# A change to a kernel

A Trainium2 kernel in raw Bass for eight cores. Each change is traced through the code before it is run; then its result is given, and at the end why.

## The inputs

From the reference program:

~~~python
D_MODEL = 1024
BATCH = 16
SEQ = 2048
DEPTH = 1
HEAD_DIM = 64
NSA_HEADS = 8
NSA_KV_GROUPS = 2
NSA_Q_PER_GROUP = NSA_HEADS // NSA_KV_GROUPS
CMP_BLOCK = 32
CMP_STRIDE = 16
CMP_HIDDEN = 128
SLC_BLOCK = 64
SLC_TOPK = 8
WINDOW = 512
FOX_HEADS = 8
Q_BLOCK = 128
D_FF = 2816
N_BUCKETS = 32
MAX_DISTANCE = 128
RMS_EPS = 1e-6
NEG_INF = -1.0e30
FORCE_BONUS = 1.0e4
NSA_W = NSA_HEADS * HEAD_DIM
NSA_KV_W = NSA_KV_GROUPS * HEAD_DIM
FOX_W = FOX_HEADS * HEAD_DIM
IN_SPLITS = (NSA_W, NSA_KV_W, NSA_KV_W, NSA_KV_W, NSA_KV_W, NSA_KV_W, NSA_KV_W, 3 * NSA_HEADS,
             FOX_W, FOX_W, FOX_W, FOX_HEADS, 2 * D_MODEL)
D_IN = sum(IN_SPLITS)
def setup_inputs(seed: int = 0) -> dict:
    key = jax.random.key(seed)
    ks = jax.random.split(key, 24)
    f32 = jnp.float32
    L = DEPTH
    def nrm(k, shape, fan_in):
        return jax.random.normal(k, shape, f32) * (fan_in ** -0.5)
    def gain(k, shape):
        return 1.0 + 0.1 * jax.random.normal(k, shape, f32)
    return {
        'x': jax.random.normal(ks[0], (BATCH, SEQ, D_MODEL), f32),
        'ffn1_norm': gain(ks[1], (L, D_MODEL)),
        'ffn1_w_up': nrm(ks[2], (L, D_MODEL, 2 * D_FF), D_MODEL),
        'ffn1_w_down': nrm(ks[3], (L, D_FF, D_MODEL), D_FF),
        'mix_norm': gain(ks[4], (L, D_MODEL)),
        'w_in': nrm(ks[5], (L, D_MODEL, D_IN), D_MODEL),
        'b_forget': jax.random.uniform(ks[6], (L, FOX_HEADS), f32, 1.0, 5.0),
        'nsa_q_gain': gain(ks[7], (L, HEAD_DIM)),
        'nsa_k_gain': gain(ks[8], (L, 3, HEAD_DIM)),
        'fox_q_gain': gain(ks[9], (L, HEAD_DIM)),
        'fox_k_gain': gain(ks[10], (L, HEAD_DIM)),
        'cmp_pos_k': 0.1 * jax.random.normal(ks[11], (L, CMP_BLOCK, HEAD_DIM), f32),
        'cmp_pos_v': 0.1 * jax.random.normal(ks[12], (L, CMP_BLOCK, HEAD_DIM), f32),
        'cmp_k_w1': nrm(ks[13], (L, CMP_BLOCK * HEAD_DIM, CMP_HIDDEN), CMP_BLOCK * HEAD_DIM),
        'cmp_k_w2': nrm(ks[14], (L, CMP_HIDDEN, HEAD_DIM), CMP_HIDDEN),
        'cmp_v_w1': nrm(ks[15], (L, CMP_BLOCK * HEAD_DIM, CMP_HIDDEN), CMP_BLOCK * HEAD_DIM),
        'cmp_v_w2': nrm(ks[16], (L, CMP_HIDDEN, HEAD_DIM), CMP_HIDDEN),
        'w_o_nsa': nrm(ks[17], (L, NSA_W, D_MODEL), NSA_W),
        'w_o_fox': nrm(ks[18], (L, FOX_W, D_MODEL), FOX_W),
        'w_out': nrm(ks[19], (L, D_MODEL, D_MODEL), D_MODEL),
        'ffn2_norm': gain(ks[20], (L, D_MODEL)),
        'ffn2_w_up': nrm(ks[21], (L, D_MODEL, 2 * D_FF), D_MODEL),
        'ffn2_w_down': nrm(ks[22], (L, D_FF, D_MODEL), D_FF),
        'rel_bias_table': 0.5 * jax.random.normal(ks[23], (N_BUCKETS, NSA_HEADS), f32),
    }
~~~

## The kernel

This version passes the check below. Parts that the changes do not touch are left out, as marked.

~~~python
import itertools
import math
from contextlib import ExitStack
import numpy as np
import ml_dtypes
import concourse.bass as bass
import concourse.mybir as mybir
from concourse.bass_utils import run_bass_kernel_spmd
F32 = mybir.dt.float32
BF16 = mybir.dt.bfloat16
AF = mybir.ActivationFunctionType
ALU = mybir.AluOpType
AX = mybir.AxisListType
S = 2048
D = 1024
DFF = 2816
NCH = 22
NEG = -30000.0
DIN = 4896
CB_ID, CB_BO, CB_E, CB_MASK, CB_OV, CB_SELC, CB_ONES, NCB = 0, 128, 256, 2304, 4352, 4384, 6432, 6560
CF_ID, CF_BONUS, CF_OH, CF_FAR, CF_ONES33, NCF = 0, 128, 640, 1024, 1152, 1280
PK_G1, PK_GM, PK_G2, PK_GQN, PK_GKC, PK_GKS, PK_GKW, PK_GQF, PK_GKF, PK_BF, PK_TAB, PK_POSK, PK_POSV, NPK = \
# ... lines 23 to 29 left out
def _host_consts():
    cb = np.zeros((128, NCB), np.float32)
# ... lines 32 to 34 left out
    for j in range(16):
        for kl in range(128):
            cb[2 * j + kl // 64, CB_E + j * 128 + kl] = 1.0
    for m in range(4):
        qc = np.arange(512)
        cb[:, CB_MASK + m * 512:CB_MASK + (m + 1) * 512] = np.where(qc[None, :] >= 128 * m + p[:, None], 0.0, NEG)
    ci = np.arange(127)[:, None] * 16
# ... lines 42 to 48 stand in the diff
            elif cp < -9:
                cb[16, CB_SELC + i * 128 + c] = 1.0
            else:
                cb[17, CB_SELC + i * 128 + c] = 1.0
    cb[:, CB_ONES:CB_ONES + 128] = 1.0
# ... lines 54 to 70 left out
def _pack_params(inp):
    pk = np.zeros((128, NPK), np.float32)
# ... lines 73 to 75 left out
    pk[:, PK_GQN] = np.tile(inp["nsa_q_gain"][0], 2)
    pk[:, PK_GKC] = np.tile(inp["nsa_k_gain"][0, 0], 2)
    pk[:, PK_GKS] = np.tile(inp["nsa_k_gain"][0, 1], 2)
    pk[:, PK_GKW] = np.tile(inp["nsa_k_gain"][0, 2], 2)
    pk[:, PK_GQF] = np.tile(inp["fox_q_gain"][0], 2)
    pk[:, PK_GKF] = np.tile(inp["fox_k_gain"][0], 2)
# ... lines 82 to 92 left out
    def at(self, k):
        return self.base + max(k, 0)
    def close(self, k):
        self.base += k
        self.n = 0
def build_nc(nseq=2):
    nc = bass.Bass("TRN2", target_bir_lowering=False)
    def din(name, shape, dt=F32):
        return nc.dram_tensor(name, list(shape), dt, kind="ExternalInput").ap()
    def dscr(name, shape, dt=BF16):
        return nc.dram_tensor(name, list(shape), dt, kind="Internal").ap()
# ... lines 104 to 113 left out
    cb_d = din("cb", [128, NCB], BF16)
# ... lines 115 to 128 left out
    aug_s = dscr("augs", [2, 6, 8, S], BF16)
    root = ExitStack()
    def sem(name):
        return Sem(root.enter_context(nc.semaphore(name)))
    serial = itertools.count()
# ... lines 134 to 140 stand in the diff
        cf = sb(root, "cf", [128, NCF], F32)
        pk = sb(root, "pk", [128, NPK], F32)
        sm = sb(root, "sm", [128, 8], F32)
        Tb = {(nm, g): sb(root, "%s_g%d" % (nm, g), [128, 512]) for nm in ("T0", "T128", "Tfar") for g in range(2)}
        Gext = [sb(root, "Gext%d" % g, [18, 512]) for g in range(2)]
        ident = cb[:, CB_ID:CB_ID + 128]
        identf = cf[:, CF_ID:CF_ID + 128]
# ... lines 148 to 150 left out
        def setup_stage():
            st = ExitStack()
            with st:
# ... lines 154 to 174 left out
                blocks = [(w_in_d, D, 0, 2848, segs_a), (w_in_d, D, 2848, 4896, [(2848, 2048, winG_s, 0)])]
# ... lines 176 to 246 left out
                            dve.tensor_copy(Tb["Tfar", g][:, :].rearrange("p (r q) -> p r q", r=4), tst2[:, :].unsqueeze(1).to_broadcast([128, 4, 128]))
# ... lines 248 to 282 left out
        def ffn_stage(f, b, src_d, dst_d, uT):
# ... lines 284 to 492 left out
            for s in s_stg:
                s.close(16 * 11 if first else 0)
            for s in (s_cg, s_cu, s_cd):
                s.close(11 if first else 0)
            s_wdst.close(16 * 11 if first else 0)
            for s in (s_pg, s_pu, s_sg, s_h):
                s.close(4 * NCH)
# ... lines 500 to 505 stand in the diff
            st = ExitStack()
# ... lines 507 to 527 stand in the diff
                    def _(pe):
                        pe.wait_ge(s_wA.h, s_wA.at(16))
                        m = 0
                        for tb in range(4):
                            for ci, (kind, r, col) in enumerate(kinds):
                                n = tb * 8 + ci
                                pe.wait_ge(s_prjf.h, s_prjf.at(n - 1))
# ... lines 535 to 548 left out
                    def _(act):
                        m = 0
                        for tb in range(4):
                            for ci, (kind, r, col) in enumerate(kinds):
                                n = tb * 8 + ci
                                act.wait_ge(s_prj.h, s_prj.at(n + 1))
                                if ci < 6:
                                    act.activation(T["sq"][m % 2][:, :], ps[ci % 2][:, :], AF.Square).then_inc(s_nsq.h, 1)
                                    act.wait_ge(s_nmm.h, s_nmm.at(m + 1))
                                    if m >= 2:
                                        act.wait_ge(s_prjf.h, s_prjf.at(8 * ((m - 2) // 6) + (m - 2) % 6 + 1))
                                    act.activation(T["rs"][m % 2][:, :], ps[7][:, :], AF.Ln, scale=1.0 / 64, bias=epsb).then_inc(s_nln.h, 1)
                                    act.wait_ge(s_nln.h, s_nln.at(m + 1))
# ... lines 562 to 570 stand in the diff
                            pb = ps[2 + tt % 2]
                            act.activation(T["Vs"][:, tt, :, 0:64], pb[:, 0:128].rearrange("p (g d) -> p g d", g=2), AF.Copy)
                            act.activation(T["Vw"][:, tt, :, 0:64], pb[:, 128:256].rearrange("p (g d) -> p g d", g=2), AF.Copy)
                            act.activation(T["gn"][:, tt, :], pb[:, 256:280], AF.Sigmoid).then_inc(s_tokf.h, 1)
                    @block.vector
                    def _(dve):
                        m = 0
                        for tb in range(4):
# ... lines 579 to 594 stand in the diff
                s.close(24)
            s_tokm.close(16)
# ... lines 597 to 599 left out
        s_kcm, s_vcm, s_vc1, s_kn = sem("kc_mm"), sem("vc_mm"), sem("vc_ones"), sem("kc_norm")
        def compress_stage(T):
            st = ExitStack()
            with st:
# ... lines 604 to 610 left out
                sq, rs = T["sq"][0], T["rs"][0]
                with nc.Block() as block:
# ... lines 613 to 619 left out
                        sp.dma_start(out=w2k[:, 64:128], in_=cw2_s[0]).then_inc(s_w2.h, 16)
                        sp.dma_start(out=w2v[:, :], in_=cw2_s[1]).then_inc(s_w2.h, 16)
# ... lines 622 to 637 stand in the diff
                        pe.wait_ge(s_pos.h, s_pos.at(2))
                        for kv in range(2):
# ... lines 640 to 659 left out
                    def _(act):
                        for kv in range(2):
                            act.wait_ge(s_hbm.h, s_hbm.at(kv + 1))
                            act.activation(hb[kv][:, :], ps[0][:, 0:1], AF.Copy).then_inc(s_hb.h, 1)
                            act.wait_ge(s_hb.h, s_hb.at(kv + 1))
                            for g in range(2):
                                act.wait_ge(s_cm.h, s_cm.at(kv * 2 + g + 1))
# ... lines 667 to 673 stand in the diff
                        act.wait_ge(s_kn.h, s_kn.at(2))
                        act.activation(rs[:, 0:127], ps[7][:, 0:127], AF.Ln, scale=1.0 / 64, bias=epsb).then_inc(s_kn.h, 1)
                        act.wait_ge(s_kn.h, s_kn.at(3))
                        act.activation(rs[:, 0:127], rs[:, 0:127], AF.Exp, scale=-0.5).then_inc(s_kn.h, 1)
# ... lines 678 to 683 left out
            s_cm.close(4)
# ... lines 685 to 890 stand in the diff
            st = ExitStack()
            with st:
                wf = sb(st, "wf", [128, 8, 8])
                ee = sb(st, "ee", [8, S], F32)
                cumn = sb(st, "cumn", [8, S], F32)
# ... lines 896 to 899 left out
                with nc.Block() as block:
# ... lines 901 to 924 left out
                    def _(act):
                        for tb in range(4):
                            act.wait_ge(s_fm.h, s_fm.at(tb + 1))
                            act.activation(ee[:, tb * 512:(tb + 1) * 512], ps[4][0:8, :], AF.Exp, scale=-1.0, bias=sm[0:8, 4:5]).then_inc(s_fe.h, 1)
# ... lines 929 to 932 left out
                        def done(inst):
                            s_ch.n += 1
                            inst.then_inc(s_ch.h, 1)
                            dve.wait_ge(s_ch.h, s_ch.at(s_ch.n))
# ... lines 937 to 1018 left out
                            dve.scalar_tensor_tensor(dst, ps[n % 2][0:64, :], gain, T["rs"][n % 2][0:64, :], ALU.mult, ALU.mult).then_inc(s_nout.h, 1)
# ... lines 1020 to 1030 left out
        def fox_attention_stage(T, oT):
            st = ExitStack()
            with st:
# ... lines 1034 to 1037 left out
                with nc.Block() as block:
                    @block.tensor
                    def _(pe):
                        def scores(t, I, h, j):
                            pe.wait_ge(s_E.h, s_E.at(t - 2))
                            q = pe.matmul(ps[t % 3][:, :], T["KTf"][:, h, j * 128:(j + 1) * 128], T["QTf"][:, h, I * 512:(I + 1) * 512],
                                          start=True, stop=(j < 4 * I))
                            if j >= 4 * I:
                                m = j - 4 * I
                                q = pe.matmul(ps[t % 3][:, :], ident, cb[:, CB_MASK + m * 512:CB_MASK + (m + 1) * 512], start=False, stop=True)
                            q.then_inc(s_S.h, 1)
                        def values(t, I, h, j):
                            oi = I * 8 + h
                            ob = ps[3 + oi % 3]
                            pe.wait_ge(s_E.h, s_E.at(t + 1))
                            if j == 0:
                                pe.wait_ge(s_Of.h, s_Of.at(oi - 2))
                                pe.matmul(ob[:, 0:260], cb[0:1, CB_E + 128:CB_E + 256], cb[0:1, CB_E + 128:CB_E + 128 + 260], start=True, stop=False)
                            for a in range(max(0, j - 4 * I), 4):
                                q = pe.matmul(ob[:, a * 65:(a + 1) * 65], Pt[t % 3][:, a * 128:(a + 1) * 128], T["Vf"][:, j, h, 0:65],
                                              start=False, stop=(j == 4 * I + 3))
                            q.then_inc(s_PV.h, 1)
                        for I in range(4):
# ... lines 1061 to 1067 left out
                            for a in range(4):
                                pe.wait_ge(s_oT.h, s_oT.at(4 * I + a))
                                pb6 = psb(6)[:, 0:512].rearrange("p (c t) -> p c t", c=4)
                                for c in range(4):
                                    q = pe.transpose(pb6[:, c, :], oftok[:, a, c * 128:(c + 1) * 128], ident)
                                q.then_inc(s_otp.h, 1)
                    @block.scalar
                    def _(act):
# ... lines 1076 to 1082 stand in the diff
                            s_ch.n += 1
                            inst.then_inc(s_ch.h, 1)
                            dve.wait_ge(s_ch.h, s_ch.at(s_ch.n))
                        for I in range(4):
                            dve.wait_ge(s_otp.h, s_otp.at(4 * I))
                            for h in range(8):
                                oi = I * 8 + h
                                Ov = ps[3 + oi % 3][:, 0:260].rearrange("p (r d) -> p r d", r=4)
                                den = Ov[:, :, 64:65].rearrange("p r d -> p (r d)")
                                rc = rcf[h % 2]
                                dve.wait_ge(s_PV.h, s_PV.at(starts[I] + (h + 1) * (4 * I + 4)))
# ... lines 1094 to 1097 left out
                                dve.sem_inc(s_Of.h, 1)
                                dve.sem_inc(s_ofh.h, 1)
                            for a in range(4):
                                tt = 4 * I + a
                                dve.wait_ge(s_otp.h, s_otp.at(tt + 1))
                                pb6 = psb(6)[:, 0:512].rearrange("p (c t) -> p c t", c=4)
                                dve.tensor_copy(oT[:, 4:8, tt * 128:(tt + 1) * 128], pb6).then_inc(s_oT.h, 1)
                    @block.sync
                    def _(sp):
                        sp.wait_ge(s_oT.h, s_oT.at(16))
# ... lines 1108 to 1120 left out
        def merge_stage(b, uT, oT):
            st = ExitStack()
            with st:
# ... lines 1124 to 1135 left out
                with nc.Block() as block:
# ... lines 1137 to 1199 left out
                    def _(dve):
                        for tb in range(4):
# ... lines 1202 to 1209 left out
                            for t in range(4):
                                tt = tb * 4 + t
                                dve.wait_ge(s_xrl[tt % 2].h, s_xrl[tt % 2].at(16 * (tt // 2 + 1)))
                                for dh in range(2):
# ... lines 1214 to 1216 left out
                                    dve.tensor_tensor(xh, ps[dh][:, :], xh, ALU.add).then_inc(s_ores.h, 1)
                    @block.gpsimd
                    def _(pool):
                        for tb in range(4):
                            for f in range(8):
# ... lines 1222 to 1226 left out
                                pool.tensor_tensor(mT[:, f, :], m1[u][:, :], m2[u][:, :], ALU.add).then_inc(s_mT.h, 1)
# ... lines 1228 to 1243 left out
        for b in range(nseq):
            with ExitStack() as seq:
                uT = sb(seq, "uT", [128, 8, S])
# ... lines 1247 to 1263 stand in the diff
                        nsa_attention_stage(T, oT)
                    forget_stage(uT)
                    with ExitStack() as att:
                        T["QTf"] = sb(att, "QTf", [70, 8, S])
                        T["KTf"] = sb(att, "KTf", [70, 8, S])
# ... lines 1269 to 1275 left out
def kernel(**inputs):
# ... lines 1277 to 1282 left out
    cb, cf = _host_consts()
    pk = _pack_params(inp)
# ... lines 1285 to 1302 left out
~~~

## The check

Each version is built for the chip and then run in the instruction-level simulator with its race detector on. The run must end, and the outputs must be finite and agree with the reference within bounds. A version can fail by a data race, a semaphore race, a deadlock, NaN or inf, wrong values, a read of memory that it has not written, or a refusal by the build. The simulator fills memory that was never written with NaN and refuses most reads of bytes that still belong to an earlier tile.

## Change 1, to the kernel above

~~~diff
--- before.py
+++ after.py
@@ -42,7 +42,7 @@
     sj = np.arange(32)[None, :] * 64
     cb[0:127, CB_OV:CB_OV + 32] = ((ci <= sj + 63) & (ci + 31 >= sj))
     for i in range(16):
-        for c in range(127):
+        for c in range(128):
             cp = c - 8 * i
             if -9 <= cp <= 6:
                 cb[6 - cp, CB_SELC + i * 128 + c] = 1.0
@@ -134,7 +134,8 @@
     def sb(st, name, shape, dt=BF16):
         return st.enter_context(nc.sbuf_tensor("%s%d" % (name.rstrip("_0123456789"), next(serial)), list(shape), dt))
     with root:
-        ps = [root.enter_context(nc.psum_tensor("ps%d" % i, [128, 512], F32)) for i in range(8)]
+        psum = root.enter_context(nc.psum_tensor("ps", [128, 4096], F32))
+        ps = [psum[:, i * 512:(i + 1) * 512] for i in range(8)]
         def psb(i):
             return ps[i][:, :].bitcast(BF16)
         cb = sb(root, "cb", [128, NCB])
@@ -500,6 +501,11 @@
             s_dn.close(32)
             s_res.close(32)
         s_wA, s_ones, s_prj, s_prjf = sem("wA_loaded"), sem("ones_filled"), sem("proj_mm"), sem("proj_free")
+        s_zero, s_augr = sem("aug_zeroed"), sem("aug_rows_loaded")
+        rows_d = [slice(0, 64), slice(64, 128)]
+        rows_n = [slice(96, 128), slice(0, 32)]
+        rows_b = [slice(64, 82), slice(32, 50)]
+        rows_z = [slice(64, 128), slice(0, 64)]
         s_nsq, s_nmm, s_nln, s_nrs, s_nout = sem("qk_sq"), sem("qk_sum"), sem("qk_ln"), sem("qk_rs"), sem("qk_normed")
         s_tokm, s_tokf = sem("tok_mm"), sem("tok_free")
         def nsa_proj_stage(uT, T):
@@ -507,21 +513,34 @@
             with st:
                 wA = sb(st, "wA", [128, 8, 1304])
                 kinds = [("q", r, r * 128) for r in range(4)] + [("ks", 0, 768), ("kw", 0, 896), ("kc", 0, 512), ("vc", 0, 640)]
-                def dest(kind, r, tb):
+                def dest(kind, r, tb, g):
                     tbs = slice(tb * 512, (tb + 1) * 512)
                     if kind == "q":
-                        return T["QTn"][:, 4 * tb:4 * tb + 4, r, :], sm[:, 2:3]
+                        return T["Qa"][g][rows_d[g], 4 * tb:4 * tb + 4, r, :], sm[rows_d[g], 2:3]
                     if kind == "ks":
-                        return T["KTs"][:, tbs], pk[:, PK_GKS:PK_GKS + 1]
-                    if kind == "kw":
-                        return T["KTw"][:, tbs], pk[:, PK_GKW:PK_GKW + 1]
-                    return T["rawk" if kind == "kc" else "rawv"][:, tbs], None
+                        return T["Kas"][g][rows_d[g], tbs], pk[rows_d[g], PK_GKS:PK_GKS + 1]
+                    return T["Kaw"][g][rows_d[g], tbs], pk[rows_d[g], PK_GKW:PK_GKW + 1]
                 with nc.Block() as block:
                     @block.sync
                     def _(sp):
                         sp.dma_start(out=wA[:, :, :], in_=winA_s.rearrange("(k p) n -> p k n", p=128)).then_inc(s_wA.h, 16)
+                        sp.wait_ge(s_zero.h, s_zero.at(8))
+                        for g in range(2):
+                            sp.dma_start(out=T["Kas"][g][rows_n[g], :], in_=cb_d[0:32, CB_E:CB_E + S]).then_inc(s_augr.h, 16)
+                            sp.dma_start(out=T["Kac"][g][rows_b[g], :, :].rearrange("p i c -> p (i c)"), in_=cb_d[0:18, CB_SELC:CB_SELC + S]).then_inc(s_augr.h, 16)
+                            sp.dma_start(out=T["Qa"][g][rows_b[g], :, :, :].rearrange("p i r q -> p i (r q)"),
+                                         in_=Gext[g][:, :].unsqueeze(1).to_broadcast([18, 16, 512])).then_inc(s_augr.h, 16)
+                        sp.wait_ge(s_augr.h, s_augr.at(96))
                     @block.gpsimd
                     def _(pool):
+                        for g in range(2):
+                            rows = rows_z[g]
+                            pool.memset(T["Kas"][g][rows, :], 0.0).then_inc(s_zero.h, 1)
+                            pool.memset(T["Kaw"][g][rows, :], 0.0).then_inc(s_zero.h, 1)
+                            pool.memset(T["Qa"][g][rows, :, :, :].rearrange("p i r q -> p (i r q)"), 0.0).then_inc(s_zero.h, 1)
+                            pool.wait_ge(s_zero.h, s_zero.at(4 * g + 3))
+                            pool.memset(T["Kac"][g][:, :, :].rearrange("p i c -> p (i c)"), 0.0).then_inc(s_zero.h, 1)
+                            pool.wait_ge(s_zero.h, s_zero.at(4 * g + 4))
                         pool.memset(T["Vs"][:, :, :, :].rearrange("p t g d -> p (t g d)"), 1.0).then_inc(s_ones.h, 1)
                         pool.memset(T["Vw"][:, :, :, :].rearrange("p t g d -> p (t g d)"), 1.0).then_inc(s_ones.h, 1)
                     @block.tensor
@@ -562,9 +581,8 @@
                                     act.activation(T["rs"][m % 2][:, :], T["rs"][m % 2][:, :], AF.Exp, scale=-0.5).then_inc(s_nrs.h, 1)
                                     m += 1
                                 else:
-                                    dst, _g = dest(kind, r, tb)
                                     act.wait_ge(s_prjf.h, s_prjf.at(n))
-                                    act.activation(dst, ps[ci % 2][:, :], AF.Copy).then_inc(s_prjf.h, 1)
+                                    act.activation(T["rawk" if kind == "kc" else "rawv"][:, tb * 512:(tb + 1) * 512], ps[ci % 2][:, :], AF.Copy).then_inc(s_prjf.h, 1)
                         act.wait_ge(s_ones.h, s_ones.at(2))
                         for tt in range(16):
                             act.wait_ge(s_tokm.h, s_tokm.at(tt + 1))
@@ -579,16 +597,20 @@
                             for ci, (kind, r, col) in enumerate(kinds):
                                 n = tb * 8 + ci
                                 if ci < 6:
-                                    dst, gain = dest(kind, r, tb)
-                                    src, rs = ps[ci % 2][:, :], T["rs"][m % 2][:, :]
-                                    if kind == "q":
-                                        src, rs = (a.rearrange("p (a q) -> p a q", a=4) for a in (src, rs))
                                     dve.wait_ge(s_nrs.h, s_nrs.at(m + 1))
                                     dve.wait_ge(s_prjf.h, s_prjf.at(n))
-                                    dve.scalar_tensor_tensor(dst, src, gain, rs, ALU.mult, ALU.mult).then_inc(s_prjf.h, 1)
+                                    for g in range(2):
+                                        dst, gain = dest(kind, r, tb, g)
+                                        src, rs = ps[ci % 2][rows_d[g], :], T["rs"][m % 2][rows_d[g], :]
+                                        if kind == "q":
+                                            src, rs = (a.rearrange("p (a q) -> p a q", a=4) for a in (src, rs))
+                                        i = dve.scalar_tensor_tensor(dst, src, gain, rs, ALU.mult, ALU.mult)
+                                    i.then_inc(s_prjf.h, 1)
                                     m += 1
             s_wA.close(16)
             s_ones.close(2)
+            s_zero.close(8)
+            s_augr.close(96)
             s_prj.close(32)
             s_prjf.close(32)
             for s in (s_nsq, s_nmm, s_nln, s_nrs):
@@ -622,16 +644,22 @@
                     @block.gpsimd
                     def _(pool):
                         pool.memset(w2k[:, :], 0.0).then_inc(s_w2z.h, 1)
-                        pool.memset(T["Vc"][:, :, :].rearrange("p g d -> p (g d)"), 1.0).then_inc(s_vc1.h, 1)
+                        pool.memset(T["Vc"][:, :, :].rearrange("p g d -> p (g d)"), 0.0).then_inc(s_vc1.h, 1)
+                        pool.wait_ge(s_vc1.h, s_vc1.at(1))
+                        pool.memset(T["Vc"][0:127, :, 64:65], 1.0).then_inc(s_vc1.h, 1)
                     @block.vector
                     def _(dve):
                         dve.tensor_copy(posT[0][:, :], pk[:, PK_POSK:PK_POSK + 32]).then_inc(s_pos.h, 1)
                         dve.tensor_copy(posT[1][:, :], pk[:, PK_POSV:PK_POSV + 32]).then_inc(s_pos.h, 1)
-                        dve.wait_ge(s_vc1.h, s_vc1.at(1))
+                        dve.wait_ge(s_vc1.h, s_vc1.at(2))
                         for g in range(2):
                             dve.tensor_copy(T["Vc"][0:127, g, 65:97], cb[0:127, CB_OV:CB_OV + 32])
                         dve.wait_ge(s_kn.h, s_kn.at(4))
-                        dve.scalar_tensor_tensor(T["KTc"][:, 0:127], ps[3][:, 0:127], pk[:, PK_GKC:PK_GKC + 1], rs[:, 0:127], ALU.mult, ALU.mult)
+                        for g in range(2):
+                            gs = rows_d[g]
+                            dve.scalar_tensor_tensor(T["Kac"][g][gs, :, 0:127], ps[3][gs, 0:127].unsqueeze(1).to_broadcast([64, 16, 127]),
+                                                     pk[gs, PK_GKC:PK_GKC + 1], rs[gs, 0:127].unsqueeze(1).to_broadcast([64, 16, 127]),
+                                                     ALU.mult, ALU.mult)
                     @block.tensor
                     def _(pe):
                         pe.wait_ge(s_cw.h, s_cw.at(64))
@@ -667,7 +695,7 @@
                                 act.activation(hs[kv][g][:, 0:127], ps[1 + g][:, 0:127], AF.Silu, bias=hb[kv][:, :]).then_inc(s_hs.h, 1)
                         act.wait_ge(s_kcm.h, s_kcm.at(1))
                         act.activation(sq[:, 0:127], ps[3][:, 0:127], AF.Square).then_inc(s_kn.h, 1)
-                        act.wait_ge(s_vc1.h, s_vc1.at(1))
+                        act.wait_ge(s_vc1.h, s_vc1.at(2))
                         for g in range(2):
                             act.wait_ge(s_vcm.h, s_vcm.at(g + 1))
                             act.activation(T["Vc"][0:127, g, 0:64], ps[4 + g][0:127, 0:64], AF.Copy)
@@ -685,206 +713,190 @@
             s_hs.close(4)
             s_kcm.close(1)
             s_vcm.close(2)
-            s_vc1.close(1)
+            s_vc1.close(2)
             s_kn.close(4)
         s_S, s_E, s_PV, s_Of = sem("scores_mm"), sem("probs"), sem("pv_mm"), sem("o_free")
         s_ch, s_sel, s_selT, s_nsel = sem("dve_chain"), sem("sel_ready"), sem("sel_transposed"), sem("nselT")
         s_cmpo, s_tmS, s_tmW, s_pad, s_otok = sem("o_cmp"), sem("o_sel"), sem("o_win"), sem("o_sum"), sem("otok")
         s_otp, s_oT = sem("o_transposed"), sem("oT_ready")
-        steps = [(i, g) for i in range(16) for g in range(2)]
+        s_selz, s_tr, s_take = sem("sel_zeroed"), sem("step_transposed"), sem("step_taken")
         nsa_tiles = []
-        nsa_last = {}
-        for n in range(-1, 32):
-            run = []
-            if n + 1 < 32:
-                run.append(("cmp", n + 1, 0, 3 * n + 4))
-            if n >= 0:
-                i, g = steps[n]
-                oi = 3 * n + (2 if n < 31 else 1)
-                run += [("sel", n, j, oi) for j in range(i + 1)]
-                run += [("win", n, j, oi + 1) for j in range(max(0, i - 4), i + 1)]
-            nsa_tiles.append(run)
-        t_index = 0
-        for run in nsa_tiles:
-            for q, (kind, n, j, oi) in enumerate(run):
-                nsa_last[kind, n] = t_index
-                t_index += 1
-        n_nsa = t_index
+        nsums = itertools.count()
+        def add_branch(kind, i, blocks):
+            for g in range(2):
+                o = next(nsums)
+                for j in blocks:
+                    nsa_tiles.append((kind, i, g, j, j == blocks[0], j == blocks[-1], o))
+        for i in range(-2, 16):
+            if i >= 0:
+                add_branch("win", i, range(max(0, i - 4), i + 1))
+            if i + 2 < 16:
+                add_branch("cmp", i + 2, range(1))
+            if i >= 0:
+                add_branch("sel", i, range(i + 1))
+        n_nsa = len(nsa_tiles)
+        n_pairs = n_nsa // 2
+        assert n_nsa == 2 * n_pairs
+        nsa_last = {(kind, i, g): t for t, (kind, i, g, j, first, last, o) in enumerate(nsa_tiles)}
+        turn_after = [0] + [nsa_last["win", i - 1, 1] // 2 for i in range(1, 17)]
+        turn_at = {p: i for i, p in enumerate(turn_after)}
         def nsa_attention_stage(T, oT):
             st = ExitStack()
             with st:
                 otok = [sb(st, "otok%d" % i, [128, 512]) for i in range(2)]
-                oacc = [sb(st, "oacc%d" % i, [128, 256], F32) for i in range(2)]
-                tmpS = sb(st, "tmpS", [128, 256], F32)
-                tmpW = sb(st, "tmpW", [128, 256], F32)
+                oc = [sb(st, "oc%d" % i, [128, 256], F32) for i in range(6)]
+                tmpS = [sb(st, "tmpS%d" % i, [128, 256], F32) for i in range(2)]
+                tmpW = [sb(st, "tmpW%d" % i, [128, 256], F32) for i in range(2)]
                 rcs = [sb(st, "rcs%d" % i, [128, 4], F32) for i in range(3)]
                 w4s = [sb(st, "w4s%d" % i, [128, 4], F32) for i in range(3)]
                 tmp32 = sb(st, "tmp32", [128, 128], F32)
                 imp = sb(st, "imp", [128, 32], F32)
                 top8 = sb(st, "top8", [128, 8], F32)
-                sel = [sb(st, "sel%d" % i, [128, 32], F32) for i in range(2)]
-                nselT = [sb(st, "nselT%d" % i, [32, 512]) for i in range(2)]
+                sel = [sb(st, "sel%d" % i, [128, 128]) for i in range(2)]
                 Pt = T["Pt"]
-                def Qof(i, g):
-                    return T["QTn"][g * 64:(g + 1) * 64, i, :, :].rearrange("p r q -> p (r q)")
-                def score_terms(kind, n, j):
-                    i, g = steps[n]
-                    gs = slice(g * 64, (g + 1) * 64)
-                    if kind == "cmp":
-                        return 127, [(T["KTc"][gs, 0:127], Qof(i, g)), (cb[0:18, CB_SELC + i * 128:CB_SELC + i * 128 + 127], Gext[g][:, :])]
-                    KT = T["KTs"] if kind == "sel" else T["KTw"]
-                    terms = [(KT[gs, j * 128:(j + 1) * 128], Qof(i, g))]
-                    if i - j < 2:
-                        terms.append((ident, Tb["T0" if i == j else "T128", g][:, :]))
-                    elif i - j == 4 and kind == "win":
-                        terms.append((ident, Tb["Tfar", g][:, :]))
-                    if kind == "sel":
-                        terms.append((cb[0:32, CB_E + j * 128:CB_E + (j + 1) * 128], nselT[n % 2][:, :]))
-                    return 128, terms
                 with nc.Block() as block:
                     @block.tensor
                     def _(pe):
-                        def scores(t, kind, n, j):
-                            bank = ps[t % 3]
-                            kp, terms = score_terms(kind, n, j)
-                            pe.wait_ge(s_E.h, s_E.at(t - 2))
-                            if kind == "sel" and j == 0:
-                                pe.wait_ge(s_nsel.h, s_nsel.at(n + 1))
-                            for q, (lhs, rhs) in enumerate(terms):
-                                m = pe.matmul(bank[0:kp, :], lhs, rhs, start=(q == 0), stop=(q == len(terms) - 1))
+                        def scores(p):
+                            for u in range(2):
+                                kind, i, g, j, first, last, o = nsa_tiles[2 * p + u]
+                                bank = ps[2 * (p % 2) + u]
+                                Q = T["Qa"][g][:, i, :, :].rearrange("p r q -> p (r q)")
+                                if kind == "cmp":
+                                    K, bias = T["Kac"][g][:, i, :], None
+                                else:
+                                    K = T["Kas" if kind == "sel" else "Kaw"][g][:, j * 128:(j + 1) * 128]
+                                    bias = (Tb["T0", g][:, :] if i == j else Tb["T128", g][:, :] if i - j == 1
+                                            else Tb["Tfar", g][:, :] if i - j == 4 and kind == "win" else None)
+                                if kind != "cmp" and turn_after[i] <= p - 3:
+                                    pe.wait_ge(s_take.h, s_take.at(i + 1))
+                                m = pe.matmul(bank[:, :], K, Q, start=True, stop=bias is None)
+                                if bias is not None:
+                                    m = pe.matmul(bank[:, :], ident, bias, start=False, stop=True)
                             m.then_inc(s_S.h, 1)
-                        def values(t, kind, n, j, oi):
-                            i, g = steps[n]
-                            oc, kp = (97, 127) if kind == "cmp" else (65, 128)
-                            V = T["Vc"][0:127, g, 0:97] if kind == "cmp" else (T["Vs"] if kind == "sel" else T["Vw"])[:, j, g, 0:65]
-                            ob = ps[3 + oi % 3]
-                            first = kind == "cmp" or j == (0 if kind == "sel" else max(0, i - 4))
-                            last = kind == "cmp" or j == i
-                            pe.wait_ge(s_E.h, s_E.at(t + 1))
-                            if first:
-                                pe.wait_ge(s_Of.h, s_Of.at(oi - 3))
-                                pe.matmul(ob[:, 0:4 * oc], cb[0:1, CB_E + 128:CB_E + 256], cb[0:1, CB_E + 128:CB_E + 128 + 4 * oc], start=True, stop=False)
-                            for r in range(4):
-                                m = pe.matmul(ob[:, r * oc:(r + 1) * oc], Pt[t % 3][0:kp, r * 128:(r + 1) * 128], V, start=False, stop=(last and r == 3))
-                            m.then_inc(s_PV.h, 1)
-                        def spread_o(i):
-                            pe.wait_ge(s_otok.h, s_otok.at(2 * i + 2))
-                            pe.wait_ge(s_oT.h, s_oT.at(i))
-                            pb6 = psb(6)[:, 0:512].rearrange("p (c t) -> p c t", c=4)
-                            for c in range(4):
-                                m = pe.transpose(pb6[:, c, :], otok[i % 2][:, c * 128:(c + 1) * 128], ident)
-                            m.then_inc(s_otp.h, 1)
-                        t = 0
-                        for n in range(-1, 32):
-                            run = nsa_tiles[n + 1]
-                            scores(t, *run[0][0:3])
-                            for q, (kind, m_, j, oi) in enumerate(run):
-                                if q + 1 < len(run):
-                                    scores(t + 1, *run[q + 1][0:3])
-                                values(t, kind, m_, j, oi)
-                                t += 1
-                            if n >= 2 and n % 2 == 0:
-                                spread_o(n // 2 - 1)
-                            if n + 1 < 32:
-                                pe.wait_ge(s_sel.h, s_sel.at(n + 2))
-                                pe.wait_ge(s_nsel.h, s_nsel.at(n + 1))
-                                pe.transpose(ps[7][0:32, 0:128], sel[(n + 1) % 2][:, :], identf).then_inc(s_selT.h, 1)
-                        spread_o(15)
+                        def values(p):
+                            for u in range(2):
+                                kind, i, g, j, first, last, o = nsa_tiles[2 * p + u]
+                                oc_ = 97 if kind == "cmp" else 65
+                                V = T["Vc"][:, g, 0:97] if kind == "cmp" else T["Vs" if kind == "sel" else "Vw"][:, j, g, 0:65]
+                                ob = ps[4 + o % 3]
+                                if first:
+                                    pe.wait_ge(s_Of.h, s_Of.at(o - 2))
+                                for r in range(4):
+                                    m = pe.matmul(ob[:, r * oc_:(r + 1) * oc_], Pt[p % 3][:, u * 512 + r * 128:u * 512 + (r + 1) * 128], V,
+                                                  start=(first and r == 0), stop=(last and r == 3), skip_group_check=True)
+                                m.then_inc(s_PV.h, 1)
+                        def turn(i):
+                            pe.wait_ge(s_take.h, s_take.at(i))
+                            if i >= 2:
+                                pe.wait_ge(s_otok.h, s_otok.at(2 * i - 2))
+                                for c in range(4):
+                                    m = pe.transpose(psb(7)[:, 512 + c * 128:512 + (c + 1) * 128], otok[i % 2][:, c * 128:(c + 1) * 128], ident)
+                            if i < 16:
+                                pe.wait_ge(s_sel.h, s_sel.at(2 * i + 2))
+                                m = pe.transpose(psb(7)[:, 0:128], sel[i % 2][:, :], ident)
+                            m.then_inc(s_tr.h, 1)
+                        scores(0)
+                        scores(1)
+                        for p in range(n_pairs):
+                            pe.wait_ge(s_E.h, s_E.at(p + 1))
+                            if p + 2 < n_pairs:
+                                scores(p + 2)
+                            values(p)
+                            if p in turn_at:
+                                turn(turn_at[p])
+                        turn(17)
                     @block.scalar
                     def _(act):
-                        t = 0
-                        for run in nsa_tiles:
-                            for kind, n, j, oi in run:
-                                kp = 127 if kind == "cmp" else 128
-                                act.wait_ge(s_S.h, s_S.at(t + 1))
-                                act.wait_ge(s_PV.h, s_PV.at(t - 2))
-                                act.activation(Pt[t % 3][0:kp, :], ps[t % 3][0:kp, :], AF.Exp).then_inc(s_E.h, 1)
-                                t += 1
+                        for p in range(n_pairs):
+                            act.wait_ge(s_S.h, s_S.at(p + 1))
+                            act.wait_ge(s_PV.h, s_PV.at(2 * (p - 2)))
+                            act.activation(Pt[p % 3][:, :], psum[:, (p % 2) * 1024:(p % 2 + 1) * 1024], AF.Exp).then_inc(s_E.h, 1)
                     @block.vector
                     def _(dve):
                         def done(inst):
                             s_ch.n += 1
                             inst.then_inc(s_ch.h, 1)
                             dve.wait_ge(s_ch.h, s_ch.at(s_ch.n))
-                        def weights_of(ob, oc, br, i, g):
-                            Ov = ps[ob][:, 0:4 * oc].rearrange("p (r d) -> p r d", r=4)
+                        def weights_of(o, oc_, br, i, g):
+                            Ov = ps[4 + o % 3][:, 0:4 * oc_].rearrange("p (r d) -> p r d", r=4)
                             den = Ov[:, :, 64:65].rearrange("p r d -> p (r d)")
                             done(dve.tensor_scalar(rcs[br][:, :], den, 1e-30, None, ALU.max))
                             done(dve.reciprocal(rcs[br][:, :], rcs[br][:, :]))
                             done(dve.tensor_tensor(w4s[br][:, :], rcs[br][:, :], T["gn"][:, i, br * 8 + 4 * g:br * 8 + 4 * g + 4], ALU.mult))
                             return Ov, w4s[br][:, :].unsqueeze(2).to_broadcast([128, 4, 64])
-                        def after_cmp(n, oi):
-                            i, g = steps[n]
-                            sl = n % 2
-                            dve.wait_ge(s_PV.h, s_PV.at(nsa_last["cmp", n] + 1))
-                            Ov, w4b = weights_of(3 + oi % 3, 97, 0, i, g)
-                            dve.wait_ge(s_otok.h, s_otok.at(n - 1))
-                            dve.tensor_tensor(oacc[sl][:, :].rearrange("p (r d) -> p r d", r=4), Ov[:, :, 0:64], w4b, ALU.mult).then_inc(s_cmpo.h, 1)
+                        def after_cmp(i, g, o):
+                            n = 2 * i + g
+                            Ov, w4b = weights_of(o, 97, 0, i, g)
+                            dve.wait_ge(s_otok.h, s_otok.at(n - 5))
+                            dve.tensor_tensor(oc[n % 6][:, :].rearrange("p (r d) -> p r d", r=4), Ov[:, :, 0:64], w4b, ALU.mult).then_inc(s_cmpo.h, 1)
                             rcb = rcs[0][:, :].unsqueeze(2).to_broadcast([128, 4, 32])
                             done(dve.tensor_tensor(tmp32[:, :].rearrange("p (r b) -> p r b", r=4), Ov[:, :, 65:97], rcb, ALU.mult))
                             dve.sem_inc(s_Of.h, 1)
                             done(dve.tensor_reduce(imp[:, :], tmp32[:, :].rearrange("p (r b) -> p b r", r=4), AX.X, ALU.add))
                             done(dve.tensor_tensor(imp[:, :], imp[:, :], cf[:, CF_BONUS + i * 32:CF_BONUS + (i + 1) * 32], ALU.add))
                             done(dve.max(top8[:, :], imp[:, :]))
-                            dve.wait_ge(s_selT.h, s_selT.at(n - 1))
-                            done(dve.tensor_scalar(sel[sl][:, :], imp[:, :], top8[:, 7:8], None, ALU.is_ge))
-                            dve.tensor_scalar(sel[sl][:, :], sel[sl][:, :], -NEG, NEG, ALU.mult, ALU.add).then_inc(s_sel.h, 1)
-                        def after_main(kind, n, oi):
-                            i, g = steps[n]
-                            br, tm, s_tm = (1, tmpS, s_tmS) if kind == "sel" else (2, tmpW, s_tmW)
-                            dve.wait_ge(s_PV.h, s_PV.at(nsa_last[kind, n] + 1))
-                            Ov, w4b = weights_of(3 + oi % 3, 65, br, i, g)
+                            dve.wait_ge(s_tr.h, s_tr.at(i - 1))
+                            dve.tensor_scalar(sel[i % 2][:, rows_n[g]], imp[:, :], top8[:, 7:8], NEG, ALU.is_lt, ALU.mult).then_inc(s_sel.h, 1)
+                        def after_main(kind, i, g, o):
+                            n = 2 * i + g
+                            br, tm, s_tm = (1, tmpS[g], s_tmS) if kind == "sel" else (2, tmpW[g], s_tmW)
+                            Ov, w4b = weights_of(o, 65, br, i, g)
                             if kind == "sel":
-                                dve.wait_ge(s_pad.h, s_pad.at(n))
+                                dve.wait_ge(s_otok.h, s_otok.at(n - 1))
                             else:
-                                dve.wait_ge(s_otok.h, s_otok.at(n))
+                                dve.wait_ge(s_pad.h, s_pad.at(n - 1))
                             done(dve.tensor_tensor(tm[:, :].rearrange("p (r d) -> p r d", r=4), Ov[:, :, 0:64], w4b, ALU.mult))
                             dve.sem_inc(s_Of.h, 1)
                             dve.sem_inc(s_tm.h, 1)
-                        def take_o(i):
-                            dve.wait_ge(s_otp.h, s_otp.at(i + 1))
-                            pb6 = psb(6)[:, 0:512].rearrange("p (c t) -> p c t", c=4)
-                            dve.tensor_copy(oT[:, 0:4, i * 128:(i + 1) * 128], pb6).then_inc(s_oT.h, 1)
-                        for n in range(-1, 32):
-                            oi = 3 * n + 4
-                            if n + 1 < 32:
-                                after_cmp(n + 1, oi)
-                            if n >= 0:
-                                oi = 3 * n + (2 if n < 31 else 1)
-                                after_main("sel", n, oi)
-                                after_main("win", n, oi + 1)
-                            if n >= 2 and n % 2 == 0:
-                                take_o(n // 2 - 1)
-                            if n + 1 < 32:
-                                dve.wait_ge(s_selT.h, s_selT.at(n + 2))
-                                if n >= 1:
-                                    dve.wait_ge(s_S.h, s_S.at(nsa_last["sel", n - 1] + 1))
-                                dve.tensor_copy(nselT[(n + 1) % 2][:, :].rearrange("p (r q) -> p r q", r=4),
-                                                ps[7][0:32, 0:128].unsqueeze(1).to_broadcast([32, 4, 128])).then_inc(s_nsel.h, 1)
-                        take_o(15)
+                        def take(i):
+                            dve.wait_ge(s_tr.h, s_tr.at(i + 1))
+                            if i < 16:
+                                for g in range(2):
+                                    m = dve.tensor_copy(T["Qa"][g][rows_n[g], i, :, :], psb(7)[rows_n[g], 0:128].unsqueeze(1).to_broadcast([32, 4, 128]))
+                            if i >= 2:
+                                m = dve.tensor_copy(oT[:, 0:4, (i - 2) * 128:(i - 1) * 128], psb(7)[:, 512:1024].rearrange("p (c t) -> p c t", c=4))
+                            m.then_inc(s_take.h, 1)
+                        dve.wait_ge(s_selz.h, s_selz.at(2))
+                        for p in range(n_pairs):
+                            for t in (2 * p, 2 * p + 1):
+                                kind, i, g, j, first, last, o = nsa_tiles[t]
+                                if last:
+                                    dve.wait_ge(s_PV.h, s_PV.at(t + 1))
+                                    if kind == "cmp":
+                                        after_cmp(i, g, o)
+                                    else:
+                                        after_main(kind, i, g, o)
+                            if p in turn_at:
+                                take(turn_at[p])
+                        take(17)
                     @block.gpsimd
                     def _(pool):
-                        for n, (i, g) in enumerate(steps):
-                            sl = n % 2
+                        for i in range(2):
+                            pool.memset(sel[i][:, :], 0.0).then_inc(s_selz.h, 1)
+                        for n in range(32):
+                            i, g = n // 2, n % 2
                             pool.wait_ge(s_cmpo.h, s_cmpo.at(n + 1))
+                            pool.wait_ge(s_tmW.h, s_tmW.at(n + 1))
+                            pool.tensor_tensor(oc[n % 6][:, :], oc[n % 6][:, :], tmpW[g][:, :], ALU.add).then_inc(s_pad.h, 1)
+                            pool.wait_ge(s_pad.h, s_pad.at(n + 1))
                             pool.wait_ge(s_tmS.h, s_tmS.at(n + 1))
-                            pool.tensor_tensor(oacc[sl][:, :], oacc[sl][:, :], tmpS[:, :], ALU.add).then_inc(s_pad.h, 1)
-                            pool.wait_ge(s_pad.h, s_pad.at(n + 1))
-                            pool.wait_ge(s_tmW.h, s_tmW.at(n + 1))
                             if g == 0:
-                                pool.wait_ge(s_otp.h, s_otp.at(i - 1))
-                            pool.tensor_tensor(otok[i % 2][:, g * 256:(g + 1) * 256], oacc[sl][:, :], tmpW[:, :], ALU.add).then_inc(s_otok.h, 1)
+                                pool.wait_ge(s_tr.h, s_tr.at(i + 1))
+                            pool.tensor_tensor(otok[i % 2][:, g * 256:(g + 1) * 256], oc[n % 6][:, :], tmpS[g][:, :], ALU.add).then_inc(s_otok.h, 1)
                     @block.sync
                     def _(sp):
-                        sp.wait_ge(s_oT.h, s_oT.at(16))
-            for s in (s_S, s_E, s_PV):
-                s.close(n_nsa)
+                        sp.wait_ge(s_take.h, s_take.at(18))
+            s_S.close(n_pairs)
+            s_E.close(n_pairs)
+            s_PV.close(n_nsa)
             s_Of.close(96)
             s_ch.close(s_ch.n)
-            for s in (s_sel, s_selT, s_nsel, s_cmpo, s_tmS, s_tmW, s_pad, s_otok):
+            for s in (s_sel, s_cmpo, s_tmS, s_tmW, s_pad, s_otok):
                 s.close(32)
-            s_otp.close(16)
-            s_oT.close(16)
+            s_selz.close(2)
+            s_tr.close(18)
+            s_take.close(18)
         s_wf, s_f1, s_fm, s_fe, s_fl = sem("wf_loaded"), sem("f_ones"), sem("f_mm"), sem("f_exp"), sem("f_log")
         s_aug = sem("aug_stored")
         def forget_stage(uT):
@@ -1076,7 +1088,7 @@
                         for t in range(320):
                             act.wait_ge(s_S.h, s_S.at(t + 1))
                             act.wait_ge(s_PV.h, s_PV.at(t - 2))
-                            act.activation(Pt[t % 3][:, :], ps[t % 3][:, :], AF.Exp).then_inc(s_E.h, 1)
+                            act.activation(Pt[t % 3][:, 0:512], ps[t % 3][:, :], AF.Exp).then_inc(s_E.h, 1)
                     @block.vector
                     def _(dve):
                         def done(inst):
@@ -1247,17 +1259,19 @@
                 ffn_stage(0, b, x_d, x1_s, uT)
                 oT = sb(seq, "oT", [128, 8, S])
                 with ExitStack() as mix:
-                    T = {"Pt": [sb(mix, "Pt%d" % i, [128, 512]) for i in range(3)],
+                    T = {"Pt": [sb(mix, "Pt%d" % i, [128, 1024]) for i in range(3)],
                          "sq": [sb(mix, "sq%d" % i, [128, 512]) for i in range(2)],
                          "rs": [sb(mix, "rs%d" % i, [128, 512], F32) for i in range(2)]}
                     with ExitStack() as att:
-                        T["QTn"] = sb(att, "QTn", [128, 16, 4, 128])
-                        for nm in ("KTs", "KTw", "rawk", "rawv"):
+                        T["Qa"] = [sb(att, "Qa%d" % g, [128, 16, 4, 128]) for g in range(2)]
+                        T["Kas"] = [sb(att, "Kas%d" % g, [128, S]) for g in range(2)]
+                        T["Kaw"] = [sb(att, "Kaw%d" % g, [128, S]) for g in range(2)]
+                        T["Kac"] = [sb(att, "Kac%d" % g, [128, 16, 128]) for g in range(2)]
+                        for nm in ("rawk", "rawv"):
                             T[nm] = sb(att, nm, [128, S])
                         for nm in ("Vs", "Vw"):
                             T[nm] = sb(att, nm, [128, 16, 2, 66])
                         T["gn"] = sb(att, "gn", [128, 16, 24], F32)
-                        T["KTc"] = sb(att, "KTc", [128, 128])
                         T["Vc"] = sb(att, "Vc", [128, 2, 98])
                         nsa_proj_stage(uT, T)
                         compress_stage(T)
~~~

### Trace

1. The hunks in order.
 - Host constants: the SELC loop runs to c=127.
 - PSUM: one [128,4096] tensor, with `ps[i]` as 512-column slices.
 - Projection: writes per-group Qa/Kas/Kaw, with memsets (`s_zero`, 8) and six DMAs (`s_augr`, 96).
 - Compress: Vc zeroed, then ones; Kac replicated 16 times.
 - Attention: tiles in pairs, score banks 0–3, sum banks 4–6, transpose bank 7, new `s_selz`, `s_tr`, `s_take`.
 - Fox: Exp writes `Pt[:, 0:512]`.
 - Allocation: Pt 1024 wide, new tiles.

2. SELC. The columns 4384+2048 = 6432 end at CB_ONES. At i=15, c=127, cp=7 takes row 17. Column 127 meets a zero row of Vc, so any finite bias there is harmless.

3. PSUM. 4096 fp32 is 16 KiB, all eight banks. `psb(7)` is 1024 bf16 columns, so 0:128 and 512:1024 both lie in bank 7. The paired Exp reads two adjacent banks in one instruction. Each matmul still stays inside one bank.

4. Are all 128 rows of the widened operands written before PE contracts over them? For g=0: rows 0:64 come from DVE, 64:128 from the memset, then 64:82 of Qa and Kac, and 96:128 of Kas, by DMA. For g=1: data 64:128, zero 0:64, rows 32:50 and 0:32. Kac is memset whole, then filled by DMA and DVE. Column 127 keeps zeros apart from the SELC rows. Nothing is unwritten, so zero times NaN cannot arise. Selection rows (96:128, 0:32) and bias rows (64:82, 32:50) are disjoint, and Kaw has zeros against both.

5. Order of memset and DMA. Pool posts 3, waits 3, posts 4, waits 4, then 7 and 8. SP has `sp.wait_ge(s_zero.h, s_zero.at(8))` ahead of the six DMAs, then waits for 96 = 6×16, the full count. DVE writes only `rows_d`, disjoint from both. The Gext source repeats by a zero step, which the Trainium skill's DMA page allows for a source.

6. Projection on DVE. Output, PSUM source, gain and rs all start at partition 0 or 64 together, so the quadrant rule holds. `i.then_inc` sits on the second of two FIFO instructions; `s_prjf` still gains one per n. The two removed `dest` kinds are written directly by ACT.

7. Compress. `s_vc1` reaches 1, Pool waits, ones go to rows 0:127 of column 64, and it reaches 2; ACT and DVE wait for 2, and the close is 2. DVE writes Kac rows by group from ps[3] after `s_kn.at(4)`, and the Kac memset and DMA belong to the preceding block. Sizes 64×16×127 agree.

8. Pair schedule: pair 0 cmp0, 1 cmp1, 2 win0, 3 cmp2, 4 sel0, 5–6 win1, 7 cmp3, 8–9 sel1, 10–12 win2. So `turn_after` is 0, 2, 6, 12, … Branches have an even tile count, so a pair straddles only groups of one branch.

9. Does a sel score read Qa before `take(i)`? sel0 is pair 4: 0 <= 1, so it waits for take 1. sel1 at 8: 2 <= 5, waits for 2. sel15 lies far past its turn. Win0 at pair 2 has 0 <= -1 false and no wait. That score is issued in trip 0, before `turn(0)`; `take(0)` writes only after `s_tr` from a later PE transpose, and the tensor page states matmuls complete in program order. A score at turn_after+2 is issued before the turn; from +3 it waits. The reads and writes are ordered either way.

10. Buffers. `scores(p+2)` follows `s_E.at(p+1)`, so its two banks are drained. ACT overwrites `Pt[p%3]` after PV 2(p-2), meaning pairs to p-3 are finished. The sum bank for o needs `s_Of` o-2, the release of o-3; DVE evacuates in o order. The removed zeroing matmul: `start=(first and r == 0)` clears the bits of the whole bank over all quadrants because M=128, so r=1..3 overwrite their columns, and later blocks accumulate. One group is open per bank. The PSUM page supports this idiom.

11. Turns. `turn(0)` needs sel 2, given by DVE at pair 0. `turn(2)` after pair 6 needs otok 2; sel0 ended at pair 4 and Pool needs `s_tr` 1. Pool's n=4 waits for `s_tr` 3, which is `turn(2)`, reading otok[0]. The last, `turn(17)`, waits for take 17 and otok 32. Bank 7 is rewritten only after `s_take.at(i)`. Eighteen turns match both closes.

12. Could DVE and Pool block each other? oc[n%6] reuse waits for otok n-5: for cmp of i=8, n=16, it needs 11, meaning step 5 g0, whose sel tile precedes and whose turn(5) is long past. Win n waits for pad n-1, sel n for otok n-1; both name n-2, whose inputs DVE produced earlier. No cycle forms. `sel` reuse waits for `s_tr.at(i-1)`, the transpose of i-2, and the zero columns are covered by `s_selz` 2.

13. Selection values. `is_lt` then times NEG gives -30000 or 0, the same as the removed pair of operations. Columns 96:128 (g0) transpose to partitions 96:128, where take copies 32 rows from 96 to 96; g1 uses 0. Each matches its E rows.

14. `s_oT` and `s_otp`, dropped from this stage, lose their increments and their closes together, so Fox's bases hold. SP waits for take 18 in place of oT 16.

15. Space in projection: visible root about 27 KB, uT and oT 65,536, mix 12,288, attention tiles 75,912, wA 20,864, about 201,500 bytes of roughly 212,992. For the Fox stages Pt adds 3 KiB, and their tiles are partly left out, so that total cannot be formed.

16. No fault was found. The riskiest new access is DVE's write of Qa selection rows beside PE score reads, closed by `pe.wait_ge(s_take.h, s_take.at(i + 1))` and the in-order transpose behind `s_tr`. The remaining doubt is a builder refusal or unseen space in the Fox projection. The forecast is a pass.

Verdict before the run: it passes the check (chance of passing: 80 in 100).

### Result

The version passed the check. It also gave the right result on a Trainium2 chip.

## Why change 1 passed

A near version failed with a data race:

~~~text
RaceCondition: Serialization hazard (Pool instruction with Q7 core 0 writing SBUF partitions 64-79 then Pool instruction with Q7 core 4 writing SBUF partitions 64-79): the earlier instruction is Pool instruction #266 and engine Pool is only synchronized with Pool instructions through #265 when the current instruction issues; two Q7 cores both reading, or both writing, the same 16 SBUF partitions at the same time can corrupt data and hang the Pool engine (seen on trn2 hardware). Make the Pool engine wait for the earlier instruction's completion before it issues the current one.
Earlier instruction:
[cut]
~~~

From that version to this one:

~~~diff
--- before.py
+++ after.py
@@ -535,8 +535,11 @@
                     def _(pool):
                         for g in range(2):
-                            pool.memset(T["Kas"][g][rows_z[g], :], 0.0).then_inc(s_zero.h, 1)
+                            rows = rows_z[g]
+                            pool.memset(T["Kas"][g][rows, :], 0.0).then_inc(s_zero.h, 1)
+                            pool.memset(T["Kaw"][g][rows, :], 0.0).then_inc(s_zero.h, 1)
+                            pool.memset(T["Qa"][g][rows, :, :, :].rearrange("p i r q -> p (i r q)"), 0.0).then_inc(s_zero.h, 1)
+                            pool.wait_ge(s_zero.h, s_zero.at(4 * g + 3))
                             pool.memset(T["Kac"][g][:, :, :].rearrange("p i c -> p (i c)"), 0.0).then_inc(s_zero.h, 1)
-                            pool.memset(T["Kaw"][g][rows_z[g], :], 0.0).then_inc(s_zero.h, 1)
-                            pool.memset(T["Qa"][g][rows_z[g], :, :, :].rearrange("p i r q -> p (i r q)"), 0.0).then_inc(s_zero.h, 1)
+                            pool.wait_ge(s_zero.h, s_zero.at(4 * g + 4))
                         pool.memset(T["Vs"][:, :, :, :].rearrange("p t g d -> p (t g d)"), 1.0).then_inc(s_ones.h, 1)
                         pool.memset(T["Vw"][:, :, :, :].rearrange("p t g d -> p (t g d)"), 1.0).then_inc(s_ones.h, 1)
~~~

The version could most easily have broken in the Pool memsets of the projection. For g=0, `rows_z[0]` starts at partition 64, while the `Kac` memset starts at 0. Q7 cores are counted from the operand's start partition, so core 0 serves partitions 64–79 in the first three memsets and core 4 serves them in the fourth. The tiles differ; the shared partitions are the hazard.

That rule comes from the message. The Trainium skill's GPSIMD page adds that consecutive Pool instructions are no barrier between cores.

`pool.wait_ge(s_zero.h, s_zero.at(4 * g + 3))` keeps it right. Only these memsets raise `s_zero`, so at g=0 a count of 3 means `Kas`, `Kaw` and `Qa` have completed before `Kac` is issued. At g=1 every memset starts at 0, so the core map no longer changes.

The near version put `Kac` straight after the `Kas` memset, with no Pool wait. Its message, core 0 and then core 4 on partitions 64–79, is that g=0 pair: no Pool wait stands among its memsets, so an earlier instruction with Pool synchronized through the one just before it is the first of them, `Kas`. There the unwaited `Kaw` memset, again starting at 64, followed `Kac` too. The near version on a chip: not run.

The trace in hindsight. The forecast was right, but the decisive risk was not the one named. Step 5 read the deciding lines, "Pool posts 3, waits 3", yet tied the waits only to SP's DMAs. It did not ask which Q7 cores serve partitions 64–79 in consecutive memsets. Step 16 named the `Qa` selection rows as riskiest; that access is sound by the lines it quotes.

Step 2 claims too much in "any finite bias there is harmless": `Exp` of a large positive bias overflows, and inf times the zero row of `Vc` is NaN. The row 17 bias is not printed; the finite result shows that it does not do this. Step 15 rests partly on a guess: "root about 27 KB" includes `pk`, whose width is left out, and the Fox total could not be formed. The result settles both of step 16's open doubts, builder refusal and space.

To carry over. When Pool instructions with different start partitions follow each other, map the Q7 cores from each operand's start.
